# A change to a kernel

A Trainium2 kernel in raw Bass. Each change is traced through the code before it is run; then its result is given, and at the end why.

## The inputs

From the reference program:

~~~python
D_MODEL = 1024
BATCH = 1
SEQ = 1024
DEPTH = 2
CTX_LEN = 256
GRID_W = 64
HGRN_HEADS = 8
HGRN_HEAD_DIM = D_MODEL // HGRN_HEADS
CHUNK = 64
CONV_WIDTH = 3
FFN_HIDDEN = ((8 * D_MODEL + 3 * 256 - 1) // (3 * 256)) * 256
N_HGRN_LAYERS = (DEPTH + 1) // 2
N_CONV_LAYERS = DEPTH // 2
N_MOD = 6
EPS = 1e-6
F_FLOOR = 1e-6
kernel_name = "hybrid_hgrn2_shortconv_dit_trunk"
_drawn_inputs = setup_inputs
def setup_inputs(seed: int = 0) -> dict:
    key = jax.random.key(seed)
    ks = jax.random.split(key, 16)
    d = D_MODEL
    def nrm(k, shape, scale):
        return scale * jax.random.normal(k, shape, jnp.float32)
    return {
        "x": nrm(ks[0], (BATCH, SEQ, d), 1.0),
        "c": nrm(ks[1], (BATCH, d), 1.0),
        "ctx": nrm(ks[2], (BATCH, CTX_LEN, d), 1.0),
        "c_ctx": nrm(ks[3], (d,), 1.0),
        "ada_w": nrm(ks[4], (DEPTH, d, N_MOD * d), 0.5 * d ** -0.5),
        "ada_b": nrm(ks[5], (DEPTH, N_MOD * d), 0.01),
        "norm_w": 1.0 + nrm(ks[6], (DEPTH, 4, d), 0.05),
        "hgrn_w_in": nrm(ks[7], (N_HGRN_LAYERS, d, 5 * d), d ** -0.5),
        "hgrn_w_out": nrm(ks[8], (N_HGRN_LAYERS, d, d), d ** -0.5),
        "hgrn_gnorm": 1.0 + nrm(ks[9], (N_HGRN_LAYERS, HGRN_HEAD_DIM), 0.05),
        "hgrn_lb": 1.0 + nrm(ks[10], (N_HGRN_LAYERS, HGRN_HEADS * HGRN_HEAD_DIM), 0.5),
        "conv_w_in": nrm(ks[11], (N_CONV_LAYERS, d, 3 * d), d ** -0.5),
        "conv_w": nrm(ks[12], (N_CONV_LAYERS, CONV_WIDTH, d), CONV_WIDTH ** -0.5),
        "conv_w_out": nrm(ks[13], (N_CONV_LAYERS, d, d), d ** -0.5),
        "ffn_w_in": nrm(ks[14], (DEPTH, d, 2 * FFN_HIDDEN), d ** -0.5),
        "ffn_w_out": nrm(ks[15], (DEPTH, FFN_HIDDEN, d), FFN_HIDDEN ** -0.5),
    }
def setup_inputs(seed=0):
    import zlib
    import numpy as np
    out = dict(_drawn_inputs(seed))
    spreads = {}
    factors = {'ctx': 37.297, 'c_ctx': 26.881, 'hgrn_gnorm': 8.731}
    for name, (base, spread) in spreads.items():
        noise = np.random.default_rng([zlib.crc32(name.encode()), seed]).standard_normal(out[name].shape)
        drawn = base * np.exp(spread * noise) if base else spread * noise
        out[name] = __import__('jax').numpy.asarray(drawn.astype(out[name].dtype))
    for name, factor in factors.items():
        out[name] = (out[name] * factor).astype(out[name].dtype)
    return out
~~~

## The kernel

This version passes the check below. Parts that the changes do not touch are left out, as marked.

~~~python
from contextlib import ExitStack
import concourse.bass as bass
from concourse import mybir
F32 = mybir.dt.float32
F32R = mybir.dt.float32r
U8 = mybir.dt.uint8
ACT = mybir.ActivationFunctionType
ALU = mybir.AluOpType
P = 128
D = 1024
KB = D // P
SEQ, CTX = 1024, 256
HALF = 512
QUARTER = 256
GRID_W = 64
HEADS = D // P
FFN = 2816
FFN_GROUPS = FFN // (2 * P)
LAT = SEQ // P
# ... lines 20 to 22 left out
LEVELS = 7
EPS = 1e-6
F_FLOOR = 1e-6
FWD, BWD = 0, 1
HEAD_PARTS = (2, 3, 0, 1, 4)
HEAD_PANELS = len(HEAD_PARTS)
# ... lines 29 to 35 left out
N_HEADS = 0
N_HGRN_OUT = N_HEADS + HEADS * HEAD_PANELS
# ... lines 38 to 45 left out
RAW_SLOTS = ((1, 2), (0, 1))
# ... lines 47 to 63 left out
O_HEADS = 0
O_CONV = O_HEADS + 2 * HEADS * HEAD_PANELS
O_END = O_CONV + 6 * KB
SCAN_BANKS = (4, 5)
U_V, U_DIAG, U_LEVEL, U_KF, U_KVF, U_KB, U_KVB, U_O, U_BC = 0, 3, 5, 19, 22, 25, 28, 31, 33
SCAN_USES = 35
# ... lines 70 to 73 left out
SCAN_STEPS = 1 + 5 * LEVELS
# ... lines 75 to 147 left out
def early(half, m):
    return (KB - 1) * half + m if m < KB - 1 else 2 * (KB - 1) + half
# ... lines 150 to 155 left out
def build_trunk(nc, x, ctx, cond, ada, ada_bias, norm_w, lb_raw, gnorm, conv_w,
# ... lines 157 to 159 left out
    def at(name, kib, shape, dt=F32):
        return nc.alloc_sbuf_tensor_at(name, shape, dt, offset=base + int(kib * 1024))
# ... lines 162 to 165 left out
    mix = at("mix", 64, [P, KB, SEQ])
# ... lines 167 to 169 left out
    mix_halves = halves_at("mixed0", (0, 2), (1, 3)), halves_at("mixed1", (0, 2), (1, 4))
    conv_h = halves_at("conv_h", (3, 7), (6, 8))
    def place(name, kib):
# ... lines 173 to 180 stand in the diff
    ada_raws = at("ada_raw", 160, [P, 2, D]), at("conv_ada_raw", 168, [P, 2, D])
    ada_first = at("ada_first", 0, [P, ADA_START, D])
# ... lines 183 to 189 left out
    mod_start = at("mod_start", 184, [P, 4, HALF])
# ... lines 191 to 199 stand in the diff
    xt_slots = tuple(tuple(at(f"xt{f}_{i}", kib, [P, D]) for i, kib in enumerate(kibs))
                     for f, kibs in enumerate(((204, 208, 160, 164), (152, 156, 160, 164))))
# ... lines 202 to 239 left out
    ident = at("ident", 214, [P, P])
# ... lines 241 to 261 left out
    gn = small("gn", 1)
# ... lines 263 to 271 left out
    out_row = small("out_row", D)
# ... lines 273 to 276 left out
    with ctx_mgr:
        psum = ctx_mgr.enter_context(nc.psum_tensor("psum", [P, 8 * HALF], F32))
        names = """panel_loaded0 panel_loaded1 w_hi_done panel_split panel_started
# ... lines 280 to 285 left out
            turned modulated modulated_v h_hi_done h_ready
# ... lines 287 to 293 stand in the diff
            product_full c_copied c_added gate_ready
            x_summed x_hi x_ready x6_summed x6_hi x6_ready""".split()
        S = {n: ctx_mgr.enter_context(nc.semaphore(n)) for n in names}
        scan_sem = [S["scan_f"], S["scan_b"]]
# ... lines 298 to 301 left out
        def bank(i, a=0, b=HALF):
            return psum[:, i * HALF + a:i * HALF + b]
        ada_row_out = [bank(0), bank(1)]
# ... lines 305 to 310 stand in the diff
            if q == CTX_Q:
# ... lines 312 to 349 left out
        def cols_of(half):
            return slice(half * HALF, (half + 1) * HALF)
# ... lines 352 to 368 left out
        def _(sp):
            def small_load(dst, src):
                sp.dma_start(dst, src).then_inc(S["small_loaded"], 16)
            def panel(n, slot, src, late=0):
                if not (isinstance(n, int) and n < 2):
                    sp.wait_ge(S["panel_split"], n - 1)
                sp.dma_start(w_raws[late][:, slot, :], src).then_inc(S[f"panel_loaded{slot}"], 16)
# ... lines 376 to 421 left out
            def stream_load(f, tb):
                src = x[tb] if f == 0 else kept[tb]
                if tb >= 4:
                    sp.wait_ge(S[f"kept{tb % 4}"], 64 * f + 16)
                    sp.wait_ge(S["turned"], T0[2 * f + 1] + 4 * ((tb - 4) // 2 + 1))
                elif f == 1:
                    sp.wait_ge(S[f"kept{tb % 4}"], 64)
                sp.dma_start(xt_slots[f][tb % 4][:, :], src).then_inc(S[f"x_loaded{tb % 4}"], 16)
            def stream_store(sub, tb, src):
                sp.wait_ge(S["x_updated"], LAT * sub + tb + 1)
                sp.dma_start(kept[tb], src).then_inc(S[f"kept{tb % 4}"], 16)
            def streams(f):
                for tb in range(LAT):
                    stream_store(2 * f, tb, xt_slots[f][tb % 4][:, :])
# ... lines 436 to 448 stand in the diff
# ... lines 449 to 452 left out
                def pair_summed(u):
                    sp.wait_ge(S["unit_summed"], summed_after(f, u, M6))
                def units_ready(k):
                    sp.wait_ge(S["unit_ready"], k + FFN_UNITS * f)
# ... lines 457 to 537 left out
        def _(pool):
# ... lines 539 to 558 left out
                                   ).then_inc(S["masks_f32"], 1)
# ... lines 560 to 566 stand in the diff
                pool.tensor_tensor(lo[:, :], raw, hi[:, :], ALU.subtract).then_inc(S["panel_split"], 1)
            def split(n, slot, places, late=0):
                pool.wait_ge(S["panel_started"], n + 1)
                split_to(n, slot, places[slot], late)
            def splits(n0, n1, places, late=0):
                with pool.Fori(n0 // 2, n1 // 2) as i:
                    for slot in range(2):
                        split(i * 2 + slot, slot, places, late)
# ... lines 575 to 597 stand in the diff
                    pool.wait_ge(S[f"raw_loaded{slot}"], count + 16 * (FFN_RAWS // 3) * f)
                def total(unit, up, gate, kind):
                    one, other, op = unit_terms(up, gate, kind)
                    pool.tensor_tensor(unit[2][:, :], one, other, op).then_inc(S["unit_summed"], 1)
                def low(k, unit, src):
                    pool.wait_ge(S["unit_hi"], k + (k0 + 1))
                    pool.tensor_tensor(unit[1][:, :], src, unit[0][:, :], ALU.subtract).then_inc(S["unit_ready"], 1)
# ... lines 605 to 707 left out
        def _(pe):
# ... lines 709 to 714 left out
            def panel_begin(n):
                pe.wait_ge(S["panel_split"], n + 1)
# ... lines 717 to 733 left out
            def turn(inst, t):
# ... lines 735 to 745 left out
                for kk in range(2):
                    for i, block in enumerate(blocks_of(q)):
                        a = kk * QUARTER + i * P
                        mm = pe.matmul(bank(b, a, a + P), chunk(stream(inst, block), 2 * f + kk),
                                       diag_of(inst, block), start=True, stop=True)
                mm.then_inc(S["turned"], 1)
            def conv_first_panels():
                places = conv_first + conv_ring[:1]
                turns_at = {(0, 1): 8, (0, 3): 9, (0, 5): 10, (0, 7): 11, (1, 4): 12, (1, 6): 13, (2, 0): 14, (2, 2): 15}
                for pos, (j, half) in enumerate(((0, 0), (1, 0), (2, 0), (2, 1), (0, 1), (1, 1))):
# ... lines 756 to 760 left out
                    pe.wait_ge(S["gemm_evac"], O_CONV + pos + 1)
                    for kb in range(KB):
# ... lines 763 to 766 left out
                        begin, mm = products(dst, places[j], kb, *conv_half(half, kb), kb == 0, kb == KB - 1)
                        if kb == 0 and half == 0:
                            begin.then_inc(S["panel_started"], 1)
                        if kb == KB - 1:
# ... lines 771 to 781 stand in the diff
                pe.wait_ge(S["ada_step"], g * 8 + 8)
                if not (isinstance(g, int) and g == 0):
                    pe.wait_ge(S["ada_evac"], g)
                for j in range(ADA_GROUP):
                    mm = pe.matmul(ada_out[:, j:j + 1], ada_acc[:, j * P:(j + 1) * P], ones[:, :],
                                   start=True, stop=True)
                mm.then_inc(S["ada_summed"], 1)
            pe.sem_inc(S["scan_full"], SCAN_USES)
            pe.sem_inc(S["panel_started"], 1)
            pe.sem_inc(S["ada_summed"], 1)
            pe.wait_ge(S["consts"], 5)
            def start_products(i):
                g = 2 * i + 1
                pe.wait_ge(S[f"ada_first{g}"], 16)
                for kb in range(KB):
                    mm = pe.matmul(ada_row_out[i], cond_pad[:, kb, :],
# ... lines 798 to 800 left out
            def start_turn(i):
                g = 2 * i + 1
                pe.wait_ge(S["ada_row_evac"], i + 1)
                for j in range(ADA_GROUP):
                    c = 2 * (ADA_GROUP * g + j)
                    mm = pe.matmul(ada_first_out[:, c:c + 2], ada_turn[:, i, j * P:(j + 1) * P], ident[:, 0:2],
# ... lines 807 to 839 left out
            def v_transposes(hh, part):
                if part == 0:
                    pe.wait_ge(S["gemm_evac"], hh * 10 + (4 + O_HEADS + 8))
                    pe.wait_ge(S["ctx_evac"], hh * 3 + (1 + 3))
                transposes(hh, U_V + part, v_t, range(4 * part, min(4 * part + 4, CHUNKS)))
            def diagonal(hh, part):
                pe.wait_ge(S["diag_ready"], hh + 1)
                b = scan_use(hh, U_DIAG + part)
                for c in range(4 * part, 4 * part + 4):
                    mm = pe.matmul(bank(b, (c % 4) * P, (c % 4 + 1) * P), chunk(k_sum, c), chunk(q, c),
                                   start=True, stop=True)
                mm.then_inc(S["scan_full"], 1)
            def level(hh, i, part):
                b = scan_use(hh, U_LEVEL + 2 * i + part)
                pe.wait_ge(S["k_merged"], hh * 4 * LEVELS + 2 * (2 * i + part) + 2)
                for d in (FWD, BWD):
                    pe.wait_ge(scan_sem[d], hh * SCAN_STEPS + (1 if i == 0 else 5 * (i - 1) + 3 + 2 * part))
                for c in range(4 * part, 4 * part + 4):
                    mm = pe.matmul(bank(b, (c % 4) * P, (c % 4 + 1) * P), chunk(k_both, c),
                                   both(q_all, c * P, 1 << i), start=True, stop=True)
                mm.then_inc(S["scan_full"], 1)
            def key_transposes(hh, d, part):
                if part == 0:
                    pe.wait_ge(scan_sem[d], hh * SCAN_STEPS + SCAN_STEPS)
                transposes(hh, (U_KF, U_KB)[d] + part, k[d], state_chunks(d)[4 * part:4 * part + 4])
            def key_values(hh, d, part):
                pe.wait_ge(S["scan_evac"], hh * ACT_EVACS + (ACT_EVACS + 3 + 3 * d + part + 1))
                b = scan_use(hh, (U_KVF, U_KVB)[d] + part)
                for j, c in enumerate(state_chunks(d)[4 * part:4 * part + 4]):
                    mm = pe.matmul(bank(b, j * P, (j + 1) * P), k_tok[:, 4 * part + j, :], v_tok[:, c, :],
                                   start=True, stop=True)
                mm.then_inc(S["scan_full"], 1)
            def outputs(hh, part):
                pe.wait_ge(S["scores_evac"], hh * SCORE_EVACS + 2 * SCORE_EVACS)
                pe.wait_ge(S["last_scores"], hh * 4 + (credit["last_scores"] + 4))
                for d in (FWD, BWD):
                    pe.wait_ge(state_sem[d], hh * STATE_OPS + 2 * STATE_OPS)
                b = scan_use(hh, U_O + part)
                for c in range(4 * part, 4 * part + 4):
                    dst = bank(b, (c % 4) * P, (c % 4 + 1) * P)
                    pe.matmul(dst, v_tok[:, CCH + c, :], scores[:, c, :], start=True, stop=False)
                    pe.matmul(dst, state[FWD][:, c, :], chunk(qd[FWD], c), start=False, stop=False)
                    mm = pe.matmul(dst, state[BWD][:, c, :], chunk(qd[BWD], c), start=False, stop=True)
                mm.then_inc(S["scan_full"], 1)
            def output_sums(hh, part):
                pe.wait_ge(S["o_squared"], hh * 2 + (credit["o_squared"] + part + 1))
                b = scan_use(hh, U_BC + part)
                pe.matmul(bank(b), ones[:, 0:1].broadcast_to([P, P]), o_sq[:, cols_of(part)], start=True, stop=True
                          ).then_inc(S["scan_full"], 1)
            def rows_products(f, dst, place, c, kb, tb, first, last):
                hi, lo = place
                tokens, cols = slice(tb % 4 * P, (tb % 4 + 1) * P), cols_of(c)
                of_hi, of_lo = (part[tb // 4][:, kb, tokens] for part in mix_halves[f])
                begin = pe.matmul(dst, of_hi, hi[:, cols], start=first, stop=False)
                pe.matmul(dst, of_hi, lo[:, cols], start=False, stop=False)
                return begin, pe.matmul(dst, of_lo, hi[:, cols], start=False, stop=last)
            def projection_rows(f, kb, n0, places):
                panel_begin(n0 + kb)
                for tb in range(2):
                    for c in range(2):
                        begin, mm = rows_products(f, bank(2 * tb + c), places[kb], c, kb, tb, kb == 0, kb == KB - 1)
                        if tb == c == 0:
                            begin.then_inc(S["panel_started"], 1)
                        if kb == KB - 1 and c == 1:
                            mm.then_inc(S["proj_full"], 1)
                        yield
            def projection_blocks(sub, inst, places):
                f = sub // 2
# ... lines 908 to 913 stand in the diff
                                                  kb == 0, kb == KB - 1)
# ... lines 915 to 927 stand in the diff
                    pe.wait_ge(S["ctx_evac"], hg * 3 + (ci + 1))
                    for kb in range(KB):
                        _, mm = products(ctx_out, ring[(parity + i) % 2], kb, hc_hi[:, kb, :], hc_lo[:, kb, :],
                                         kb == 0, kb == KB - 1)
                    mm.then_inc(S["ctx_full"], 1)
                def first_pair():
                    for slot in range(2):
                        panel_begin(N_HEADS + slot)
                    for half in range(2):
                        for kb in range(KB):
                            pe.wait_ge(S["h_ready"], 12 * half + 2 * (kb // 2) + 2)
                            for slot in range(2):
                                begin, mm = products(bank(2 * half + slot), ring[slot], kb, h_hi[:, kb, cols_of(half)],
# ... lines 941 to 949 left out
                        if half == 0:
# ... lines 951 to 955 left out
                            turn(0, 16)
                            context_block(1, 1)
# ... lines 958 to 966 stand in the diff
                                first_pair()
                            continue
# ... lines 969 to 972 left out
                    ada_sums(hg)
                it = steps()
# ... lines 975 to 980 stand in the diff
                        v_transposes(hs, part)
                        slots(1)
# ... lines 983 to 1011 left out
            with pe.Fori(0, HEADS // 2 - 1) as i:
                head(i * 2 + 1, 1, i * 2)
# ... lines 1014 to 1025 stand in the diff
                def readers_done(u, l):
# ... lines 1027 to 1177 left out
        def _(act):
            def copy(dst, src, sem, func=ACT.Copy, **kw):
                nc.scalar.activation(dst, src, func, **kw).then_inc(S[sem], 1)
            def constants():
                act.wait_ge(S["consts"], 5)
            def x_norm(inst, block, junk):
                n = D0[inst] + normed(inst).index(block)
                copy(junk[:, :], stream(inst, block), "x_squared", ACT.Square, accum_out=x_squares[:, block:block + 1])
                act.wait_ge(S["x_squared"], n + 1)
                copy(x_std[:, block:block + 1], x_squares[:, block:block + 1], "x_std_done", ACT.Sqrt,
                     scale=1.0 / D, bias=eps[:, 0:1])
            def y_norm(sub, tb, src, junk):
                n = LAT * sub + tb
                copy(junk[:, :], src, "y_squared", ACT.Square, accum_out=y_squares[:, tb:tb + 1])
                act.wait_ge(S["y_squared"], n + 1)
                copy(y_std[:, tb:tb + 1], y_squares[:, tb:tb + 1], "y_std_done", ACT.Sqrt,
                     scale=1.0 / D, bias=eps[:, 0:1])
# ... lines 1195 to 1287 left out
            def first_pair(evacuate_ctx):
                def gates_out(half):
                    for d in (FWD, BWD):
                        act.wait_ge(S["gemm_full"], 2 * half + d + 1)
# ... lines 1292 to 1298 left out
                evacuate_ctx(1, z[BWD][:, 0:CTX])
# ... lines 1300 to 1305 stand in the diff
                    o = hg * 10 + (O_HEADS + 2 * i + half)
                    act.wait_ge(S["gemm_full"], o + 1)
                    copy(dst, bank(2 * ((parity + i) % 2) + half), "gemm_evac", **kw)
                def evacuate_ctx(ci, dst):
                    act.wait_ge(S["ctx_full"], hg * 3 + (ci + 1))
# ... lines 1311 to 1322 left out
                if hs is not None:
                    act.wait_ge(S["gemm_evac"], hs * 10 + (4 + O_HEADS + 4))
                    act.wait_ge(S["ctx_evac"], hs * 3 + 3)
                    act.wait_ge(S["scan_full"], hs * SCAN_USES + SCAN_USES)
# ... lines 1327 to 1330 left out
                    for part in range(3):
                        n = min(4, CHUNKS - 4 * part)
# ... lines 1333 to 1345 stand in the diff
                        act.wait_ge(S["scan_full"], hs * SCAN_USES + (SCAN_USES + U_DIAG + 2))
                    else:
                        act.wait_ge(S["scan_full"], hs * SCAN_USES + (SCAN_USES + U_LEVEL + 2 * i - 2 + part + 1))
                    for d in (FWD, BWD):
                        if i > 0:
                            act.wait_ge(scan_sem[d], hs * SCAN_STEPS + (5 * (i - 1) + 2 + 2 * part))
# ... lines 1352 to 1360 left out
                if hg is not None and hs is not None:
# ... lines 1362 to 1375 stand in the diff
                    merge_keys(3, 1)
                if hg is not None and hs is not None:
                    evacuate_ctx(1, z[BWD][:, 0:CTX])
                merge_level(4)
                if hg is not None:
                    if hs is not None:
                        act.wait_ge(S["scan_full"], hs * SCAN_USES + (SCAN_USES + U_DIAG + 2))
                        act.wait_ge(S["scan_b"], hs * SCAN_STEPS + 1)
                    act.wait_ge(S["head_scaled"], hg + 1)
# ... lines 1385 to 1392 left out
                if hs is not None:
                    b = 1 << LAST
                    for part in range(2):
                        src = bank(scan_bank(U_LEVEL + 2 * LAST + part)).rearrange("p (c t) -> p c t", t=P)
# ... lines 1397 to 1406 stand in the diff
                    for half in range(2):
                        evacuate(3, half, cols(v_t, half, CTX))
                    evacuate_ctx(2, v_t[:, 0:CTX])
                if hs is not None:
                    for part in range(2):
                        b = scan_bank(U_O + part)
                        copy(cols(o_sq, part), bank(b), "o_squared", ACT.Square)
                    for part in range(2):
# ... lines 1415 to 1421 stand in the diff
                        evacuate(4, half, cols(g, half))
            head(0, None, 0)
            with act.Fori(0, HEADS // 2 - 1) as i:
                head(i * 2 + 1, i * 2, 1)
                head(i * 2 + 2, i * 2 + 1, 0)
            head(HEADS - 1, HEADS - 2, 1)
# ... lines 1428 to 1441 stand in the diff
                        for t in range(2 * tb - 6, 2 * tb - 2):
                            turned_raw(inst, t)
# ... lines 1444 to 1455 stand in the diff
                def c_of(u):
                    return c_sets[1 if isinstance(u, int) and u == 1 else 0]
# ... lines 1458 to 1476 left out
# ... lines 1477 to 1483 stand in the diff
                for j in range(2):
# ... lines 1485 to 1613 left out
        def _(dve):
            V = nc.vector
            def tt(dst, a, b, op, sem):
                V.tensor_tensor(dst, a, b, op).then_inc(S[sem], 1)
# ... lines 1618 to 1638 left out
            def x_norm(inst, block):
                n = D0[inst] + normed(inst).index(block)
                c = slice(block, block + 1)
                dve.wait_ge(S["x_std_done"], n + 1)
                V.reciprocal(x_rstd[:, c], x_std[:, c]).then_inc(S["x_rstd_done"], 1)
                dve.wait_ge(S["x_rstd_done"], n + 1)
                i = normed(inst).index(block)
                ring_of = 6 if inst == 0 else 4
                if i >= ring_of:
                    dve.wait_ge(S["turned"], turned_after(inst, normed(inst)[i - ring_of]))
                elif inst > 0:
                    dve.wait_ge(S["turned"], T0[inst])
                V.tensor_scalar(diag_of(inst, block), ident[:, :], x_rstd[:, c], None, ALU.mult
                                ).then_inc(S["diag_done"], 1)
# ... lines 1653 to 1672 left out
            def projection(sub, inst):
                f = sub // 2
                p = LAT * f
                dve.wait_ge(S["row_ready"], sub + 1)
                for tb in range(LAT):
# ... lines 1678 to 1680 left out
                        x_lows(f, 2 * tb - 6, 4)
# ... lines 1682 to 1692 stand in the diff
                dve.wait_ge(S[f"ada_first{2 * i}"], 16)
                for kb in range(KB):
                    src = ada_first[:, ADA_GROUP * 2 * i + kb // 2, (kb % 2) * HALF:(kb % 2 + 1) * HALF]
                    for cond_of in range(2):
                        acc = start_acc[:, i, cond_of, :]
                        weight = silu_cond[:, 2 * kb + cond_of:2 * kb + cond_of + 1]
                        if kb == 0:
                            V.tensor_scalar(acc, src, weight, None, ALU.mult).then_inc(S["start_step"], 1)
# ... lines 1701 to 1753 left out
                        V.tensor_scalar(ada_acc[:, :], src, weight, None, ALU.mult).then_inc(S["ada_step"], 1)
# ... lines 1755 to 1762 left out
            def head(gemm_of, scan_of):
# ... lines 1764 to 1800 left out
                def states(d, part):
                    order = state_chunks(d)
                    for j in range(4 * part, min(4 * part + 4, CHUNKS - 1)):
# ... lines 1804 to 1808 left out
                        def place(s):
                            return state[d][:, first + step * (1 if s == 1 else s - 2), :]
# ... lines 1811 to 1818 left out
                if hs is not None:
# ... lines 1820 to 1827 left out
                    dve.wait_ge(S["sigmoids"], hs * 4 + 4)
                    if hg is not None:
                        scale_of_head()
                    dve.wait_ge(S["gates_done"], hs * 4 + 5)
# ... lines 1832 to 1840 stand in the diff
                        tt(scores[:, 4 * part:4 * part + 4, :], bank(use).rearrange("p (c t) -> p c t", t=P),
                           ident[:, :].unsqueeze(1).broadcast_to([P, 4, P]), ALU.mult, "scores_evac")
# ... lines 1843 to 1850 left out
                    if hg is not None:
                        for a in range(2, ADA_GROUP):
                            ada_rows(hg, a)
# ... lines 1854 to 1864 stand in the diff
                        dve.wait_ge(S["orstd_ready"], hs * 2 + part + 1)
# ... lines 1866 to 1873 left out
            with dve.Fori(0, HEADS // 2 - 1) as i:
# ... lines 1875 to 1885 stand in the diff
                def c_of(u):
                    return c_sets[1 if isinstance(u, int) and u == 1 else 0]
                def add(u, a, b):
# ... lines 1889 to 1897 left out
                def hidden_part(u, block, half):
                    cols = cols_of(half)
                    done = u * 2 + (2 * PAIRS * f + half + 1)
                    up, gate = c_of(u)[:, 2 + half, :], c_of(u)[:, half, :]
                    hi, lo = hidden_of(block)
# ... lines 1903 to 1998 left out
            dve.wait_ge(S["mix_split"], early(0, KB - 1))
# ... lines 2000 to 2006 stand in the diff
            def conv_block(blk, outputs=4):
# ... lines 2008 to 2014 left out
                dve.wait_ge(S["gemm_evac"], blk * 6 + (4 + O_CONV + outputs))
# ... lines 2016 to 2052 left out
        kb, m = w.shape[0] // P, w.shape[1] // parts // P
# ... lines 2054 to 2082 left out
~~~

## The check

Each version is built for the chip and then run in the instruction-level simulator with its race detector on. The run must end, and the outputs must be finite and agree with the reference within bounds. A version can fail by a data race, a semaphore race, a deadlock, NaN or inf, wrong values, a read of memory that it has not written, or a refusal by the build. The simulator fills memory that was never written with NaN and refuses most reads of bytes that still belong to an earlier tile. The race detector takes semaphore waits and drains, with what follows from them, as order. Queue order serves between TensorE's matmuls and transposes, except in the row-tile case below; on another engine it does not order a compute instruction's write after an earlier compute instruction's read, whatever the distance. It also counts as data races, when nothing orders them, two engines on one PSUM bank and 32-partition quadrant, reads included; two matmuls from different row tiles of one tiling mode into one bank and quadrant; and two Pool instructions in which different Q7 cores both read or both write the same 16 partitions, the cores being counted from each operand's start partition. A wait on an engine's compute instruction covers its earlier compute instructions. Most reads of SBUF or PSUM bytes last written under another tensor's name are refused, padding included.

## Change 1, to the kernel above

~~~diff
--- before.py
+++ after.py
@@ -173,8 +173,10 @@
         return at(name + "_hi", kib, [P, D], F32R), at(name + "_lo", kib + 4, [P, D], F32R)
     w_raws = at("w_raw", 168, [P, 2, D]), at("conv_w_raw", 176, [P, 2, D])
     ring = place("w0", 112), place("w1", 120)
-    row_at = {kib: place(f"row_{kib}", kib) for kib in (96, 104, 128, 136, 144, 152)}
-    hgrn_rows = (ring[0], ring[1], row_at[96], row_at[104], row_at[128], row_at[136], row_at[144], row_at[152])
+    row_kib = (112, 96, 104, 160, 120, 128, 136, 168)
+    hgrn_rows = tuple(place(f"hgrn_row{r}", kib) for r, kib in enumerate(row_kib))
+    row_raws = tuple(at(f"hgrn_row{r}_raw", kib + 4, [P, D]) for r, kib in enumerate(row_kib))
+    last_mix = at("last_mix", 30, [P, 2, 16 * HALF])[:, :, 0:HALF]
     conv_ring = place("conv_w0", 144), place("conv_w1", 152)
     conv_first = place("conv_first0", 64), place("conv_first1", 72)
     conv_rows = tuple(place(f"conv_row{i}", kib) for i, kib in enumerate((80, 88, 204, 48, 56, 128, 136, 144)))
@@ -191,9 +193,9 @@
     mod_ffn = at("mod_ffn", 204, [P, 4, HALF])
     modulated = (mod_start, None, mod_ffn, None)
     junk_start = at("junk_start", 200, [P, D])
-    junk_proj = at("junk_proj", 168, [P, D])
+    junk_proj = at("junk_proj0", 144, [P, D]), at("junk_proj1", 168, [P, D])
     junk_ffn = at("junk_ffn", 184, [P, D])
-    proj_scaled = at("proj_scaled", 172, [P, D])
+    proj_scaled = at("proj_scaled0", 148, [P, D]), at("proj_scaled1", 172, [P, D])
     raw_b = at("raw_b0", 64, [P, KB, SEQ]), at("raw_b1", 96, [P, KB, SEQ])
     ys = at("y0", 64, [P, LAT, D]), at("y1", 96, [P, LAT, D])
     xt_end = at("xt_end0", 16, [P, LAT, D]), at("xt_end1", 0, [P, LAT, D])
@@ -287,7 +289,8 @@
             proj_full proj_evac y_scaled x_updated row_full row_ready
             sigmoids gates_done diag_ready scan_f scan_b k_merged scan_full scan_evac scores_evac last_scores state_f state_b
             gate_sig head_scaled gs_ready o_squared o_gated ostd_ready orstd_ready mix_ready mods_ready
-            mix_hi mix_split
+            mix_hi mix_split part_full part_evac fill_done row_loaded0 row_loaded1 row_loaded2 row_loaded3
+            row_loaded4 row_loaded5 row_loaded6 row_loaded7
             hidden_done hidden_hi_done hidden_ready partial_full partial_evac
             conv_done conv_hi conv_lo ada_half0 ada_half1 kept0 kept1 kept2 kept3
             raw_loaded0 raw_loaded1 raw_loaded2 unit_summed unit_hi unit_ready unit_started
@@ -305,6 +308,11 @@
         ada_first_out = bank(3, 0, 2 * ADA_START)
         ctx_out = bank(6, 0, CTX)
         ada_out = bank(7, 0, ADA_GROUP)
+        PARTS = [(tb, c) for tb in (2, 3, 4, 5, 6, 7) for c in range(2)]
+        def part_of(tb, c):
+            return raw_b[0][:, 4 * c:4 * c + 4, tb * P:(tb + 1) * P]
+        def as_blocks(ap):
+            return ap.rearrange("p (k t) -> p k t", t=P)
         def turned_to(low, inst, t):
             q, f = turns(inst)[t]
             rows = slice(2 * f, 2 * f + 2)
@@ -436,13 +444,29 @@
                     if tb in (3, 5):
                         stream_load(f, tb + 1)
                         stream_load(f, tb + 2)
-            for r in range(6):
-                panel(N_HGRN_OUT + r, r % 2, w_hgrn_out[r])
+            def row_load(r):
+                sp.dma_start(row_raws[r][:, :], w_hgrn_out[r]).then_inc(S[f"row_loaded{r}"], 16)
+            sp.wait_ge(S["gemm_full"], O_CONV - 2)
+            sp.wait_ge(S["ctx_full"], 3 * HEADS)
+            for r in range(3):
+                row_load(r)
+            sp.wait_ge(S["ada_step"], 8 * HEADS)
+            row_load(3)
+            sp.wait_ge(S["panel_split"], N_HGRN_OUT)
+            row_load(7)
+            sp.wait_ge(S["gemm_full"], O_CONV)
+            row_load(4)
+            sp.wait_ge(S["sigmoids"], 4 * HEADS)
+            row_load(5)
+            for d in (FWD, BWD):
+                sp.wait_ge(scan_sem[d], (HEADS - 1) * SCAN_STEPS + 1)
+            sp.wait_ge(S["scan_full"], HEADS * SCAN_USES + (U_DIAG + 2))
+            sp.wait_ge(S["gs_ready"], HEADS)
+            row_load(6)
             sp.wait_ge(S["mix_ready"], credit["mix_ready"] + 2 * HEADS)
             for tb in range(2):
                 stream_load(0, tb)
-            for r in range(6, KB):
-                panel(N_HGRN_OUT + r, r % 2, w_hgrn_out[r])
+            sp.wait_ge(S["fill_done"], 1)
             for tb in range(2, 4):
                 stream_load(0, tb)
             def ffn_loads(f, w_in, w_out):
@@ -560,7 +584,7 @@
             def split_to(n, slot, place, late=0):
                 hi, lo = place
                 raw = w_raws[late][:, slot, :]
-                pool.wait_ge(S[f"panel_loaded{slot}"], (n - slot) * 8 + 16)
+                pool.wait_ge(S[f"panel_loaded{slot}"], (n - slot) * 8 + (16 - 64 * late))
                 pool.tensor_tensor(hi[:, :], raw, zero[:, 0:1].broadcast_to([P, D]), ALU.add
                                    ).then_inc(S["w_hi_done"], 1)
                 pool.wait_ge(S["w_hi_done"], n + 1)
@@ -575,23 +599,27 @@
             for slot in range(2):
                 split_to(N_HEADS + slot, slot, ring[slot])
             splits(2, N_HGRN_OUT, ring)
-            def mix_low(half):
+            def mix_low(half, ms):
                 hi, lo = mix_halves[0][0][half], mix_halves[0][1][half]
-                for m in range(KB - 1):
+                for m in ms:
                     pool.wait_ge(S["mix_hi"], early(half, m) + 1)
                     pool.tensor_tensor(lo[:, m, :], mix[:, m, cols_of(half)], hi[:, m, :], ALU.subtract
                                        ).then_inc(S["mix_split"], 1)
-            pool.wait_ge(S["gemm_full"], O_CONV)
-            split_to(N_HGRN_OUT, 0, hgrn_rows[0])
-            mix_low(0)
-            split_to(N_HGRN_OUT + 1, 1, hgrn_rows[1])
-            pool.wait_ge(S["ctx_full"], 3 * HEADS)
-            for r in (2, 3):
-                split_to(N_HGRN_OUT + r, r % 2, hgrn_rows[r])
-            mix_low(1)
-            pool.wait_ge(S["scan_full"], HEADS * SCAN_USES + (U_O + 2))
-            for r in range(4, KB):
-                split_to(N_HGRN_OUT + r, r % 2, hgrn_rows[r])
+            def row_low(r):
+                pool.wait_ge(S["w_hi_done"], N_HGRN_OUT + r + 1)
+                pool.tensor_tensor(hgrn_rows[r][1][:, :], row_raws[r][:, :], hgrn_rows[r][0][:, :], ALU.subtract
+                                   ).then_inc(S["panel_split"], 1)
+            for r in range(4):
+                row_low(r)
+            mix_low(0, range(4))
+            row_low(4)
+            mix_low(0, (4,))
+            row_low(5)
+            mix_low(0, (5,))
+            row_low(6)
+            mix_low(0, (6,))
+            mix_low(1, range(KB - 1))
+            row_low(7)
             def ffn_units(f):
                 k0 = FFN_UNITS * f
                 def raw_ready(slot, count):
@@ -771,11 +799,11 @@
                             mm.then_inc(S["gemm_full"], 1)
                         if (pos, kb) in turns_at:
                             turn(2, turns_at[pos, kb])
-            def out_rows(sub):
+            def out_rows(sub, b=4):
                 pe.wait_ge(S["mods_ready"], 2 * sub + 1)
                 for kb in range(KB):
                     c = sub * KB + kb
-                    mm = pe.matmul(bank(4 + kb // 4, (kb % 4) * P, (kb % 4 + 1) * P),
+                    mm = pe.matmul(bank(b + kb // 4, (kb % 4) * P, (kb % 4 + 1) * P),
                                    out_scale[:, c:c + 1].broadcast_to([P, P]), ident[:, :], start=True, stop=True)
                 mm.then_inc(S["row_full"], 1)
             def ada_sums(g):
@@ -908,6 +936,16 @@
                 pe.wait_ge(S["row_ready"], sub + 1)
                 for tb in range(2, LAT):
                     pe.wait_ge(S["proj_evac"], LAT * (sub // 2) + tb - 1)
+                    if f == 0:
+                        for c in range(2):
+                            dst = bank(2 * (tb % 2) + c)
+                            pe.matmul(as_blocks(dst), ident[:, :], part_of(tb, c), start=True, stop=False)
+                            _, mm = rows_products(f, dst, places[KB - 1], c, KB - 1, tb, False, True)
+                        mm.then_inc(S["proj_full"], 1)
+                        if tb % 2 == 1:
+                            for t in range(4):
+                                turn(inst, 4 * (tb // 2 - 1) + t)
+                        continue
                     for kb in range(KB):
                         for c in range(2):
                             _, mm = rows_products(f, bank(2 * (tb % 2) + c), places[kb], c, kb, tb,
@@ -915,13 +953,31 @@
                         if tb % 2 == 1 and kb % 2 == 1:
                             turn(inst, 4 * (tb // 2 - 1) + kb // 2)
                     mm.then_inc(S["proj_full"], 1)
-            def out_start():
-                for _ in range(16):
-                    yield
+            def fill():
                 pe.wait_ge(S["gemm_evac"], 4 + O_CONV)
-                for kb in range(4):
+                for kb in range(KB - 1):
+                    panel_begin(N_HGRN_OUT + kb)
                     pe.wait_ge(S["mix_split"], early(0, kb) + 1)
-                    yield from projection_rows(0, kb, N_HGRN_OUT, hgrn_rows)
+                    for tb in (2, 3):
+                        for c in range(2):
+                            begin, mm = rows_products(0, bank(2 * (tb % 2) + c), hgrn_rows[kb], c, kb, tb,
+                                                      kb == 0, kb == KB - 2)
+                            if tb == 2 and c == 0:
+                                begin.then_inc(S["panel_started"], 1)
+                            if kb == KB - 2:
+                                mm.then_inc(S["part_full"], 1)
+                            yield
+                out_rows(0, 6)
+                for i, (tb, c) in enumerate(PARTS[4:] + [(0, 0), (0, 1), (1, 0), (1, 1)]):
+                    pe.wait_ge(S["part_evac"], i + 1)
+                    if tb >= 4:
+                        pe.wait_ge(S["mix_split"], early(1, KB - 2) + 1)
+                    for kb in range(KB - 1):
+                        _, mm = rows_products(0, bank(2 * (tb % 2) + c), hgrn_rows[kb], c, kb, tb, kb == 0,
+                                              tb >= 4 and kb == KB - 2)
+                        if kb == KB - 2:
+                            mm.then_inc(S["part_full" if tb >= 4 else "fill_done"], 1)
+                        yield
             def head(gemm_of, parity, scan_of, first=False):
                 hg, hs = gemm_of, scan_of
                 def context_block(i, ci):
@@ -958,9 +1014,8 @@
                             turn(0, 17)
                 def steps():
                     if hg is None:
-                        yield from out_start()
-                        while True:
-                            yield
+                        yield from fill()
+                        return
                     for i in range(HEAD_PANELS):
                         if first and i < 2:
                             if i == 0:
@@ -975,6 +1030,35 @@
                 def slots(n):
                     for _ in range(n):
                         next(it)
+                if hg is None:
+                    for part in range(3):
+                        v_transposes(hs, part)
+                    for part in range(2):
+                        diagonal(hs, part)
+                        slots(3)
+                    for i in range(LEVELS):
+                        for part in range(2):
+                            level(hs, i, part)
+                            slots((4, 4, 3, 3, 3, 3, 3)[i])
+                    slots(3)
+                    for d in (FWD, BWD):
+                        for part in range(3):
+                            key_transposes(hs, d, part)
+                            slots(1)
+                        for part in range(3):
+                            key_values(hs, d, part)
+                            slots(2)
+                    slots(4)
+                    for part in range(2):
+                        outputs(hs, part)
+                        slots(1)
+                    slots(1)
+                    for part in range(2):
+                        output_sums(hs, part)
+                        slots(3)
+                    for _ in it:
+                        pass
+                    return
                 if hs is not None:
                     slots(7)
                     for part in range(3):
@@ -1014,12 +1098,14 @@
                 head(i * 2 + 2, 0, i * 2 + 1)
             head(HEADS - 1, 1, HEADS - 2)
             head(None, 0, HEADS - 1)
-            for kb in range(4, KB):
-                pe.wait_ge(S["mix_split"], early(0, kb) + 1)
-                for _ in projection_rows(0, kb, N_HGRN_OUT, hgrn_rows):
-                    pass
+            panel_begin(N_HGRN_OUT + KB - 1)
             pe.wait_ge(S["mix_split"], 2 * KB)
-            out_rows(0)
+            for tb in range(2):
+                for c in range(2):
+                    begin, mm = rows_products(0, bank(2 * tb + c), hgrn_rows[KB - 1], c, KB - 1, tb, False, True)
+                    if tb == c == 0:
+                        begin.then_inc(S["panel_started"], 1)
+                mm.then_inc(S["proj_full"], 1)
             projection_blocks(0, 1, hgrn_rows)
             def ffn(f):
                 p0, k0 = PARTIALS * f, FFN_UNITS * f
@@ -1300,6 +1386,21 @@
                 for t in range(18, 20):
                     turned(0, t)
                 gates_out(1)
+            def out_row_copy(sub):
+                act.wait_ge(S["row_full"], sub + 1)
+                act.wait_ge(S["x_updated"], LAT * sub)
+                b = 6 if sub == 0 else 4
+                copy(out_row[:, :], psum[:, b * HALF:(b + 2) * HALF], "row_ready")
+            def row_high(r):
+                act.wait_ge(S[f"row_loaded{r}"], 16)
+                copy(hgrn_rows[r][0][:, :], row_raws[r][:, :], "w_hi_done")
+            def mix_highs(half, ms):
+                for m in ms:
+                    copy(mix_halves[0][0][half][:, m, :], mix[:, m, cols_of(half)], "mix_hi")
+            def part_out(i):
+                tb, c = PARTS[i]
+                act.wait_ge(S["part_full"], i + 1)
+                copy(part_of(tb, c), as_blocks(bank(2 * (tb % 2) + c)), "part_evac")
             def head(gemm_of, scan_of, parity):
                 hg, hs = gemm_of, scan_of
                 def evacuate(i, half, dst, **kw):
@@ -1333,13 +1434,15 @@
                         chunks_out(U_V + part, v_tok[:, 4 * part:4 * part + n, :], n)
                     act.wait_ge(S["gemm_evac"], hs * 10 + (4 + O_HEADS + 10))
                     constants()
-                    copy(mix[:, bass.ds(hs, 1), :], g[:, :].unsqueeze(1), "gate_sig", ACT.Sigmoid)
                     if hg is None:
                         act.wait_ge(S["gemm_full"], O_CONV)
                         act.wait_ge(S["mix_ready"], credit["mix_ready"] + 2 * (KB - 1))
-                        for half in range(2):
-                            for m in range(KB - 1):
-                                copy(mix_halves[0][0][half][:, m, :], mix[:, m, cols_of(half)], "mix_hi")
+                        mix_highs(0, range(4))
+                        copy(last_mix, g[:, :].rearrange("p (h t) -> p h t", h=2), "gate_sig", ACT.Sigmoid)
+                        mix_highs(0, range(4, KB - 1))
+                        row_high(4)
+                    else:
+                        copy(mix[:, bass.ds(hs, 1), :], g[:, :].unsqueeze(1), "gate_sig", ACT.Sigmoid)
                 def merge_keys(i, part):
                     if i == 0:
                         act.wait_ge(S["gates_done"], hs * 4 + 5)
@@ -1362,14 +1465,25 @@
                     for half in range(2):
                         evacuate(0, half, cols(z[FWD], half, CTX))
                 merge_level(0)
+                if hg is None:
+                    row_high(5)
                 if hg is not None and hs is not None:
                     evacuate_ctx(0, z[FWD][:, 0:CTX])
                 merge_level(1)
+                if hg is None:
+                    row_high(6)
+                    mix_highs(1, range(3))
                 if hg is not None and hs is not None:
                     evacuate(1, 0, cols(z[BWD], 0, CTX))
                 merge_level(2)
+                if hg is None:
+                    mix_highs(1, range(3, KB - 1))
                 if hs is not None:
                     merge_keys(3, 0)
+                if hg is None:
+                    row_high(7)
+                    for i in range(4):
+                        part_out(i)
                 if hg is not None and hs is not None:
                     evacuate(1, 1, cols(z[BWD], 1, CTX))
                 if hs is not None:
@@ -1397,10 +1511,19 @@
                         for d in (FWD, BWD):
                             rows, cs = slice(K_HALF[d] * b, K_HALF[d] * b + b), slice(Q_HALF[d] * b, Q_HALF[d] * b + b)
                             copy(scores[rows, 4 * part:4 * part + 4, cs], src[rows, :, cs], "last_scores")
+                    if hg is None:
+                        out_row_copy(0)
+                        for i in (4, 5):
+                            part_out(i)
                     for part in range(3):
                         key_tokens(FWD, part)
+                    if hg is None:
+                        part_out(6)
                     for part in range(3):
                         key_tokens(BWD, part)
+                    if hg is None:
+                        for i in (7, 8, 9):
+                            part_out(i)
                 if hg is not None:
                     if hs is not None:
                         act.wait_ge(S["scan_full"], hs * SCAN_USES + (SCAN_USES + U_V + 3))
@@ -1415,7 +1538,13 @@
                         b = scan_bank(U_BC + part)
                         act.activation(cols(o_sq, part), bank(b), ACT.Sqrt, bias=eps[:, 0:1], scale=1.0 / P
                                        ).then_inc(S["ostd_ready"], 1)
+                if hg is None:
+                    for i in (10, 11):
+                        part_out(i)
                 if hg is not None:
+                    if isinstance(hg, int) and hg == HEADS - 1:
+                        for r in range(4):
+                            row_high(r)
                     if hs is not None:
                         act.wait_ge(S["gs_ready"], hs + 1)
                     for half in range(2):
@@ -1428,14 +1557,11 @@
             head(None, HEADS - 1, 0)
             for half in range(2):
                 act.wait_ge(S["mix_ready"], credit["mix_ready"] + 2 * (KB - 1) + half + 1)
-                copy(mix_halves[0][0][half][:, KB - 1, :], mix[:, KB - 1, cols_of(half)], "mix_hi")
-            def out_row_copy(sub):
-                act.wait_ge(S["row_full"], sub + 1)
-                act.wait_ge(S["x_updated"], LAT * sub)
-                copy(out_row[:, :], psum[:, 4 * HALF:6 * HALF], "row_ready")
+                copy(mix_halves[0][0][half][:, KB - 1, :], last_mix[:, half, :], "mix_hi")
             def projection(sub, inst):
                 f = sub // 2
-                out_row_copy(sub)
+                if f == 1:
+                    out_row_copy(sub)
                 act.wait_ge(S["mods_ready"], 2 * inst)
                 for tb in range(LAT):
                     if tb >= 3 and tb % 2 == 1:
@@ -1444,12 +1570,12 @@
                         x_highs(f, 2 * tb - 6, 4)
                     if tb > 0:
                         act.wait_ge(S["x_updated"], LAT * sub + tb)
-                        x_norm(inst, tb - 1, junk_proj)
+                        x_norm(inst, tb - 1, junk_proj[f])
                     if tb in (4, 6):
                         for k in (tb - 4, tb - 3):
                             first_high(f, k)
                     act.wait_ge(S["proj_full"], LAT * f + tb + 1)
-                    y_norm(sub, tb, psum[:, 2 * (tb % 2) * HALF:2 * (tb % 2 + 1) * HALF], junk_proj)
+                    y_norm(sub, tb, psum[:, 2 * (tb % 2) * HALF:2 * (tb % 2 + 1) * HALF], junk_proj[f])
             def ffn(f):
                 k0, sub = FFN_UNITS * f, 2 * f
                 inst = sub + 1
@@ -1477,7 +1603,7 @@
                 first_high(f, 4)
                 copy_m2(0, 0)
                 act.wait_ge(S["x_updated"], LAT * sub + LAT)
-                x_norm(inst, LAT - 1, junk_proj)
+                x_norm(inst, LAT - 1, junk_proj[f])
                 copy_m4(0, 1)
                 first_high(f, 5)
                 x_highs(f, 12, 2)
@@ -1682,11 +1808,11 @@
                     if tb > 0:
                         x_norm(inst, tb - 1)
                     dve.wait_ge(S[f"x_loaded{tb % 4}"], (16, 64)[f] + 16 * (tb // 4 + 1))
-                    V.scalar_tensor_tensor(proj_scaled[:, :], psum[:, 2 * (tb % 2) * HALF:2 * (tb % 2 + 1) * HALF],
+                    V.scalar_tensor_tensor(proj_scaled[f][:, :], psum[:, 2 * (tb % 2) * HALF:2 * (tb % 2 + 1) * HALF],
                                            y_scale(sub, tb), out_row[:, :], ALU.mult, ALU.mult
                                            ).then_inc(S["proj_evac"], 1)
                     dve.wait_ge(S["proj_evac"], p + tb + 1)
-                    tt(slot[:, :], slot[:, :], proj_scaled[:, :], ALU.add, "x_updated")
+                    tt(slot[:, :], slot[:, :], proj_scaled[f][:, :], ALU.add, "x_updated")
                 x_norm(inst, LAT - 1)
             dve.wait_ge(S["silu_done"], 1)
             for i in range(2):
@@ -1832,9 +1958,14 @@
                     tt(k_sum[:, :], lat(k[FWD]), lat(k[BWD]), ALU.add, "diag_ready")
                     q_and_totals(FWD)
                     q_and_totals(BWD)
-                    own = mix[:, bass.ds(hs, 1), :]
+                    if hg is None:
+                        own, gate = last_mix, g[:, :].rearrange("p (h t) -> p h t", h=2)
+                        halves_of = [last_mix[:, part:part + 1, :] for part in range(2)]
+                    else:
+                        own, gate = mix[:, bass.ds(hs, 1), :], g[:, :].unsqueeze(1)
+                        halves_of = [own[:, :, part * HALF:(part + 1) * HALF] for part in range(2)]
                     dve.wait_ge(S["gate_sig"], hs + 1)
-                    V.scalar_tensor_tensor(own, own, gn[:, 0:1], g[:, :].unsqueeze(1), ALU.mult, ALU.mult
+                    V.scalar_tensor_tensor(own, own, gn[:, 0:1], gate, ALU.mult, ALU.mult
                                            ).then_inc(S["gs_ready"], 1)
                     for part in range(2):
                         use = scan_bank(U_DIAG + part)
@@ -1854,11 +1985,11 @@
                     dve.wait_ge(S["gs_ready"], hs + 1)
                     for part in range(2):
                         use = scan_bank(U_O + part)
-                        half = own[:, :, part * HALF:(part + 1) * HALF]
+                        half = halves_of[part]
                         dve.wait_ge(S["o_squared"], hs * 2 + (credit["o_squared"] + part + 1))
                         tt(half, bank(use).unsqueeze(1), half, ALU.mult, "o_gated")
                     for part in range(2):
-                        half = own[:, :, part * HALF:(part + 1) * HALF]
+                        half = halves_of[part]
                         dve.wait_ge(S["ostd_ready"], hs * 2 + (credit["ostd_ready"] + part + 1))
                         rstd = o_sq[:, part * HALF:(part + 1) * HALF]
                         V.reciprocal(rstd, rstd).then_inc(S["orstd_ready"], 1)
@@ -1875,11 +2006,11 @@
                 head(i * 2 + 1, i * 2)
                 head(i * 2 + 2, i * 2 + 1)
             head(HEADS - 1, HEADS - 2)
-            head(None, HEADS - 1)
             dve.wait_ge(S["ada_evac"], HEADS)
             tt(out_scale[:, 0:KB], mods[:, 2 * KB:3 * KB], nw[:, KB:2 * KB], ALU.mult, "mods_ready")
             weigh(in_scale[:, KB:2 * KB], mods[:, 4 * KB:5 * KB], nw[:, 2 * KB:3 * KB], "mods_ready")
             tt(out_scale[:, KB:2 * KB], mods[:, 5 * KB:6 * KB], nw[:, 3 * KB:4 * KB], ALU.mult, "mods_ready")
+            head(None, HEADS - 1)
             def ffn(f):
                 p0 = PARTIALS * f
                 y, xt = ys[f], xt_end[f]
@@ -2000,7 +2131,7 @@
             for half in range(2):
                 dve.wait_ge(S["mix_hi"], early(half, KB - 1) + 1)
                 hi, lo = mix_halves[0][0][half], mix_halves[0][1][half]
-                tt(lo[:, KB - 1, :], mix[:, KB - 1, cols_of(half)], hi[:, KB - 1, :], ALU.subtract, "mix_split")
+                tt(lo[:, KB - 1, :], last_mix[:, half, :], hi[:, KB - 1, :], ALU.subtract, "mix_split")
             dve.wait_ge(S["mods_ready"], 3)
             projection(0, 1)
             ffn(0)
~~~

### Trace

1. The diff, hunk by hunk.
 - Layout: `row_kib` places eight HGRN output rows, hi at kib and lo at kib+4. `row_raws` alias the lo bytes. `last_mix` takes 30–32 and 62–64 KiB.
 - `junk_proj` and `proj_scaled` become per-f pairs (144/148 and 168/172).
 - New semaphores: `part_full`, `part_evac`, `fill_done`, `row_loaded0..7`.
 - `PARTS` and `part_of` keep partial sums in `raw_b0` (64–96 KiB).
 - SP: `row_load` replaces the panel loads, and a `fill_done` wait precedes `stream_load(0, 2..3)`.
 - Pool: `panel_loaded` count for late panels; `row_low`, `mix_low` by ranges.
 - PE: `out_rows(sub, b)`, partial reload in `projection_blocks`, `fill`, a separate schedule for the last head, last-panel products.
 - ACT: `row_high`, `mix_highs`, `part_out`, earlier `out_row_copy`.
 - DVE: `proj_scaled[f]`, `last_mix` gating, mods before `head(None, …)`, final lo from `last_mix`.

2. Row bytes in place. `row_high` writes hi from raw; `row_low` computes raw − hi onto the raw bytes. Could Pool overwrite raw while ACT reads it? `pool.wait_ge(S["w_hi_done"], N_HGRN_OUT + r + 1)` puts it after ACT's copy, and ACT issues rows 0–3, then 4, 5, 6, 7, so the count is in row order. The output matches its source element for element, and both are SBUF operands, legal for Pool. This closes.

3. Late panel count. Hgrn rows no longer increment `panel_loaded0/1`: eight panels, four per slot, 64 fewer. `16 - 64 * late` removes exactly 64 for the late panels. The SP-side `panel_split` numbering survives because `row_low` still increments it eight times. This closes.

4. `last_mix`. The tensor is 2×16×512×4 B = 64 KiB, but the view touches only 2 KiB at 30 and 2 KiB at 62. ACT writes it by Sigmoid after `gemm_full >= O_CONV`, DVE waits `gate_sig`, and the final hi copies wait `mix_ready`. The overlaps at 30 and 62 depend on left-out tensors, so nothing is concluded from them.

5. Slots of `fill`. The first stage yields 7 × 4 = 28 times. The second has 8 + 4 = 12 items of 7 yields, 84 more, total 112. PE slots: diagonals 6, levels 2×(4+4+15) = 46 (52), 3 (55), keys 2×(3+6) = 18 (73), 4 (77), outputs 2 (79), 1 (80), sums 6 (86), and the `for _ in it` drain takes the rest. No `next` exceeds the generator.

6. Deadlock between PE and ACT? Item 0 follows yield 28, reached in level 2, so it starts in the slots of level 3 part 0 and needs `part_evac >= 1`. ACT's `part_out(0..3)` follows `merge_keys(3, 0)`, which PE has fed by level 2 part 0. Its `row_high(7)` needs `row_loaded7`, issued on SP after `panel_split >= N_HGRN_OUT`, early. `part_out(6)` needs `part_full >= 7`, item 2, done at yield 49 and within the levels' 52. `part_out(9)` needs item 5, yield 70, within the 77 before outputs. Item 10 needs `part_evac >= 11`, and `part_out(10)` follows the Sqrt fed by `output_sums`, which PE issues by slot 83, before yield 99. `out_rows(0, 6)` needs `mods_ready >= 1`, now ahead of DVE's last head. No cycle shows.

7. Partial buffer. `part_out(0)` writes part (2, 0): blocks 0–3, tokens 256–383, in `mix` bytes. Do `mix_highs` and `mix_low` still need them? PE waits `mix_split` for each kb through 6 before `part_full`, so half 0 has been read. Items with tb ≥ 4 wait `early(1, 6) + 1` = 14, all of half 1. The last head's gate no longer uses `mix` block 7. Closed.

8. Banks. Item (0, 0) overwrites bank 0, last used by part (6, 0), index 8. It is item 8 and waits `part_evac >= 9`, so that copy is done. Items 9–11 wait 10, 11, 12, one per bank. Closed.

9. Stream loads against rows. xt slots of f = 0 are at kibs (204, 208, 160, 164), so `xt0_2` is 160–164 and `xt0_3` 164–168. `row_kib[3]` is 160: `hgrn_row3_hi` is 160–164 and its lo 164–168. These are the same bytes. What makes SP wait for row 3's last reader?

10. The guard is `sp.wait_ge(S["fill_done"], 1)`. The increment sits inside the item loop: `if kb == KB - 2: mm.then_inc(S["part_full" if tb >= 4 else "fill_done"], 1)`. The items (0, 0), (0, 1), (1, 0), (1, 1) each give one, so the count goes 1, 2, 3, 4. Value 1 arrives when (0, 0) ends, at yield 28 + 9×7 = 91. Items (0, 1), (1, 0), (1, 1), yields 92 to 112, still run kb = 3, and `rows_products` reads `hi[:, cols]` and `lo[:, cols]` of `hgrn_rows[3]` in each.

11. Could another SP wait cover those reads? The one before is `mix_ready >= credit + 2 * HEADS`, ending the last head on DVE. It needs `output_sums(1)`, issued by slot 83, and the Sqrt and reciprocal after it. It is not fed by items 9–11. `stream_load(0, 2)` and `(0, 3)` have tb < 4 and f = 0, so they take neither branch and add no wait. PE has no wait on `x_loaded2/3` either. The DMA write and PE's later reads have no path in either direction; a wait on PE's (0, 0) covers earlier PE instructions only.

12. Same question for slots 204 and 208: no row lies there, and these loads keep their old `mix_ready` wait. `junk_proj[0]` at 144 and `proj_scaled[0]` at 148 avoid all eight rows. Row 7 at 168–176 stays alive in `projection_blocks` and meets neither. So the collision is confined to row 3.

13. Weighing. The race on 160–168 KiB is unordered on every schedule, since no semaphore path exists from the last three fill items to SP. A detector working by order, not by timing, should report it wherever the accesses fall. Wrong values would follow only if the DMA lands early, and no hang or build refusal appears in the printed lines. The forecast is a data race between the `xt0_2`/`xt0_3` loads and PE's reads of row 3.

Verdict before the run: it fails with a data race (chance of passing: 4 in 100).

### Result

The version failed with a data race.

~~~text
RaceCondition: Single-core race (core 0)
WRITE(xt0_2_145) without proper synchronization with prior op READ(hgrn_row3_hi_76) which is PE instruction #4029, but this WRITE is only synchronized with PE instructions through #4017. The current op is SDMA packets on HWDGE queue of SP (qSPDynamicHW) engines 0,1,2,3,4,5,6,7,8,9,10,11,12,13,14,15 (#97 on engine 0).
Prior Instruction I-5606 :  PE Matmult out=[dt.float32@psum_set+512:[[4096, 128], [1, 512]]] in=[dt.float32r@hgrn_row3_hi_76_set+512:[[1024, 128], [1, 512]], dt.float32r@mixed0_lo0_54_set+1536:[[4096, 128], [1, 128]]] start_tensor_calc=False stop_tensor_calc=False tile_size=(128, 128) tile_position=(0, 0) 
Current Instruction I-582 :  SP DMACopy wait:S[fill_done]>=1 out=[dt.float32@xt0_2_145_set:[[1024, 128], [1, 1024]]] in=[dt.float32@in_x_set+262144:[[1024, 128], [1, 1024]]] queue=qSPDynamicHW mode=Copy oob_is_err=True cce_op=AluOpType.bypass single_packet=False ant_dge_precooked=True  update:S[x_loaded2]+=16
~~~

## Trying a fix

Step 10 found this fault. The DMA into xt0_2 waits for S[fill_done]>=1, which reaches PE #4017, while PE #4029 reads hgrn_row3_hi. Its psum_set+512 is bank 1, mixed0_lo0 +1536 is kb = 3: item (0, 1). The wait must count all four increments.

~~~diff
--- before.py
+++ after.py
@@ -467,5 +467,5 @@
             for tb in range(2):
                 stream_load(0, tb)
-            sp.wait_ge(S["fill_done"], 1)
+            sp.wait_ge(S["fill_done"], 4)
             for tb in range(2, 4):
                 stream_load(0, tb)
~~~

The fourth increment stands on the kb = 6 product of item (1, 1), after every read of row 3; later products use only row 7. That orders both loads into 160 to 168 KiB. Item (1, 1) waits for part_evac at 12, which part_out(11) supplies without needing these loads, so no cycle appears. The remaining risk is a fault hidden in the later projection or in left-out tensors sharing the moved bytes. Chance of passing: 80 in 100.

The patched version passed the check.

The run confirms that a wait for 4 removes the reported race and that no second fault shows in the simulator; the patched version was not run on a chip. The patch cures the fault. It gives up the overlap of loading `xt0_2` and `xt0_3` during the last three fill items. Another place to mend is `row_kib[3]`, by moving row 3 off 160 KiB, but the printed lines do not show a free place.

## Why change 1 failed

The rule comes from the code and the message: a wait on a count covers PE only up to the instruction that raised it to that count. Before the change no HGRN output row lay in the bytes of these two slots: the rows stood at 96, 104, 128, 136, 144 and 152 KiB and in `ring`, at 112 and 120.

A chip would be exposed too: the Trainium skill's overview calls unsynchronised concurrent access to the same memory a real hazard. Actual corruption there was not run.

The trace in hindsight. Steps 9 to 11 decided it, and they hold: the shared bytes, the four increments against a wait for 1, and the missing path from the later items to SP.

Step 4 left the overlaps of `last_mix` open because they rest on left-out tensors. The pass of the patched version settles that doubt for the simulator, along with the deadlock and partial-buffer questions of steps 6 and 7.

To carry over. When a load reuses bytes still read by a loop that raises its semaphore once per item, check that the awaited count is at least that of the last item reading those bytes, or that some other wait orders the load after it.
